# A change to a kernel

A Trainium2 kernel in Tile for eight cores. Each change is traced through the code before it is run; then its result is given, and at the end why.

## The inputs

From the reference program:

~~~python
D_MODEL = 1024
BATCH = 1
SEQ = 512
DEPTH = 2
LRU_WIDTH = D_MODEL
LRU_BLOCKS = 8
LRU_BLOCK = LRU_WIDTH // LRU_BLOCKS
CONV_WIDTH = 4
LRU_C = 8.0
FOX_HEADS = 16
FOX_HEAD_DIM = D_MODEL // FOX_HEADS
FOX_WIDTH = FOX_HEADS * FOX_HEAD_DIM
FOX_BLOCK = 128
MLSTM_HEADS = 8
MLSTM_HEAD_DIM = D_MODEL // MLSTM_HEADS
MLSTM_WIDTH = MLSTM_HEADS * MLSTM_HEAD_DIM
MLSTM_CHUNK = 64
N_BRANCHES = 3
PEER_HEADS = 8
PEER_TOPK = 16
N_KEYS = 128
N_EXPERTS = N_KEYS * N_KEYS
PEER_QDIM = 256
PEER_HALF = PEER_QDIM // 2
PEER_BLOCK = 64
NORM_EPS = 1e-6
IN_SIZES = (LRU_WIDTH, 3 * FOX_WIDTH, FOX_HEADS, 3 * MLSTM_WIDTH, 2 * MLSTM_HEADS, MLSTM_WIDTH, N_BRANCHES * D_MODEL)
IN_COLS = LRU_WIDTH + 3 * FOX_WIDTH + FOX_HEADS + 3 * MLSTM_WIDTH + 2 * MLSTM_HEADS + MLSTM_WIDTH + N_BRANCHES * D_MODEL
kernel_name = 'hybrid_rglru_fox_mlstm_peer'
~~~

The reference program's inputs, by name, type and shape, before any split over the cores:

~~~text
x: bfloat16 [1, 512, 1024]
norm1_w: bfloat16 [2, 1024]
w_in: bfloat16 [2, 1024, 11296]
lru_conv_w: bfloat16 [2, 4, 1024]
lru_conv_b: bfloat16 [2, 1024]
lru_wa: bfloat16 [2, 8, 128, 128]
lru_ba: bfloat16 [2, 1024]
lru_wx: bfloat16 [2, 8, 128, 128]
lru_bx: bfloat16 [2, 1024]
lru_lambda: bfloat16 [2, 1024]
fox_fgate_b: bfloat16 [2, 16]
mlstm_igate_b: bfloat16 [2, 8]
mlstm_fgate_b: bfloat16 [2, 8]
mlstm_norm_w: bfloat16 [2, 1024]
merge_gate_b: bfloat16 [2, 3072]
w_br_lru: bfloat16 [2, 1024, 1024]
w_br_fox: bfloat16 [2, 1024, 1024]
w_br_mlstm: bfloat16 [2, 1024, 1024]
w_out: bfloat16 [2, 1024, 1024]
norm2_w: bfloat16 [2, 1024]
peer_wq: bfloat16 [2, 1024, 2048]
peer_subkeys1: bfloat16 [2, 128, 128]
peer_subkeys2: bfloat16 [2, 128, 128]
peer_u: bfloat16 [2, 16384, 1024]
peer_v: bfloat16 [2, 16384, 1024]
final_norm_w: bfloat16 [1024]
~~~

## The kernel

This version passes the check below. Parts that the changes do not touch are left out, as marked.

~~~python
from contextlib import ExitStack
import concourse.bass as bass
from concourse import mybir
from concourse.kernels.custom_comms.mesh import tile_mesh_allgather_device, tile_mesh_alltoall_device
BF = mybir.dt.bfloat16
F16 = mybir.dt.float16
F32 = mybir.dt.float32
U32 = mybir.dt.uint32
ALU = mybir.AluOpType
AF = mybir.ActivationFunctionType
AX = mybir.AxisListType
G8 = [list(range(8))]
# ... lines 13 to 31 left out
def kernel(tc, ins, outs):
    nc = tc.nc
    V, A, PE, GP, SP = nc.vector, nc.scalar, nc.tensor, nc.gpsimd, nc.sync
    pid = SP.partition_id()
    pidv = V.partition_id()
    NLE, EXPT, GELU = "natural_log_exp_and_others", "exp_and_others", "gelu_apprx_tanh_and_others"
    HF = [slice(0, 32), slice(32, 64)]
    with (
        tc.sbuf_pool(name="const", bufs=1) as cp,
# ... lines 41 to 46 stand in the diff
            return pp.tile([128, 512 if dt == F32 else 1024], dt, name=name, tag="mm")
        def sm_ps(name, dt=F32):
            return pp.tile([128, 512 if dt == F32 else 1024], dt, name=name, tag="sm")
        BUFS = {"E1": 3, "P": 2, "PT": 2, "Et": 2}
        def tl(name, shape, dt, tag):
            return ap_.tile(list(shape), dt, name=name, tag=tag, bufs=BUFS.get(tag, 1))
        def big(name, shape=(128, 8, 1024), dt=BF):
            return wp.tile(list(shape), dt, name=name, tag="big", bufs=5)
        def after(dma, inst):
            tc.add_manual_dep(dma.ins, inst.ins.name,
                              mybir.DependencyInfo(mybir.DependencyClass.Sync, mybir.DependencyReason.SCHED_ONLY),
                              reason="order")
# ... lines 59 to 64 left out
        for i in range(4):
            SP.dma_start(out=x_sb[:, i, :], in_=ins["x"][0, i * 128:(i + 1) * 128, :])
        xo = tl("xo", [64, 1024], BF, "Et")
        for h in range(2):
            SP.dma_start(out=xo[HF[h], :], in_=ins["x"][0, bass.ds(256 * h + pid * 32, 32), :])
        rows = cp.tile([128, 128], BF, name="rows")
        V.memset(rows[:], 0.0)
        SP.dma_start(out=rows[58:64, :],
                     in_=ins["merge_gate_b"].rearrange("l (b c) -> (l b) c", b=3)[:, bass.ds(pid * 128, 128)])
        SEG = dict(lru=0, fq=1024, fk=2048, fv=3072, mq=4112, mk=5136, mv=6160, mo=7200,
                   g0=8224, g1=9248, g2=10272)
        WO = {s: i * 128 for i, s in enumerate(("lru", "fq", "fk", "mq", "mk", "mo", "g0", "g1", "g2", "fv", "mv", "g"))}
        def load_win(l, split=False):
# ... lines 78 to 80 left out
            vv = wt[:, 8 * WO["fv"]:8 * WO["fv"] + 2048].rearrange("p (k c) -> p k c", k=8)
            v["v"] = vv
            v["fv"], v["mv"] = vv[:, :, 0:128], vv[:, :, 128:256]
            wax = wt[:, 8 * 1536:8 * 1536 + 256].rearrange("p (a c) -> p a c", a=2)
            wgl = cp.tile([128, 8, 32], BF, name=f"wgl{l}", tag="wgl")
            def ld(s):
                return SP.dma_start(out=v[s], in_=wl[:, :, bass.ds(SEG[s] + pid * 128, 128)])
            SP.dma_start(out=wgl[:, :, 0:16], in_=wl[:, :, 4096:4112])
            SP.dma_start(out=wgl[:, :, 16:32], in_=wl[:, :, 7184:7200])
            wg = v["g"]
            V.memset(wg, 0.0)
            for c, off in ((0, bass.ds(2 * pidv, 1)), (32, bass.ds(1 + 2 * pidv, 1)),
                           (64, bass.ds(24 + pidv, 1)), (96, bass.ds(16 + pidv, 1))):
                V.tensor_copy(wg[:, :, c:c + 1], wgl[:, :, off])
            ld("lru")
            ld("fq")
# ... lines 97 to 103 stand in the diff
                    if m is not None:
                        after(d, m)
            if split:
                rest(segs[:3])
                return v, lambda m: rest(segs[3:], m)
            rest(segs)
            return v
        w_cur = load_win(0)
        for q, (r, src) in enumerate((
# ... lines 113 to 118 left out
            (A if q % 2 == 0 else GP).dma_start(out=rows[r:r + src.shape[0], :], in_=src)
        gbb = cp.tile([128, 2], BF, name="gbb")
        V.memset(gbb[:], 0.0)
        for p, src in ((0, ins["fox_fgate_b"][:, 0:1]), (32, ins["fox_fgate_b"][:, 1:2]),
                       (64, ins["mlstm_fgate_b"][:, :]), (96, ins["mlstm_igate_b"][:, :])):
            GP.dma_start(out=gbb[p:p + 1, :], in_=src.rearrange("l o -> o l"))
        identh = cp.tile([128, 128], F16, name="identh")
        identb = cp.tile([128, 128], BF, name="identb")
        for t in (identh, identb):
            GP.memset(t[:], 0.0)
            GP.affine_select(t[:], t[:], pattern=[[-1, 128]], compare_op=ALU.not_equal,
                             fill=1.0, base=0, channel_multiplier=1)
        onesb = cp.tile([128, 128], BF, name="onesb")
        V.memset(onesb[:], 1.0)
        maskb = cp.tile([128, 128], F16, name="maskb")
        GP.memset(maskb[:], 0.0)
        GP.affine_select(maskb[:], maskb[:], pattern=[[-1, 128]], compare_op=ALU.is_ge,
                         fill=-60000.0, base=0, channel_multiplier=1)
        mask01 = cp.tile([128, 128], F16, name="mask01")
        GP.memset(mask01[:], 1.0)
        GP.affine_select(mask01[:], mask01[:], pattern=[[1, 128]], compare_op=ALU.is_ge,
                         fill=0.0, base=0, channel_multiplier=-1)
        iota = cp.tile([128, 128], F16, name="iota")
        GP.iota(iota[:], pattern=[[1, 128]], base=0, channel_multiplier=0,
                allow_small_or_imprecise_dtypes=True)
        sel = tl("sel", [128, 16, 8, 16], F16, "C4")
# ... lines 145 to 153 stand in the diff
        V.memset(self_[32:33, 1, :], -1.0)
        V.memset(self_[64:65, 2, :], -1.0)
        V.memset(self_[96:97, 2, :], 1.0)
        selcol = cp.tile([128, 2], F32, name="selcol")
        V.memset(selcol[:], 0.0)
        V.memset(selcol[64:65, 0:1], -1.0)
        V.memset(selcol[96:97, 0:1], 1.0)
        V.memset(selcol[64:65, 1:2], 1.0)
        one11 = cp.tile([128, 1], F32, name="one11")
        V.memset(one11[:], 1.0)
        epsc = cp.tile([128, 1], F32, name="epsc")
        V.memset(epsc[:], EPS)
        tiny = cp.tile([128, 1], F32, name="tiny")
        V.memset(tiny[:], 1e-37)
        ones256 = onesb[:, 0:1].broadcast_to([128, 256])
# ... lines 169 to 171 left out
        ssq = cp.tile([128, 12], F32, name="ssq")
# ... lines 173 to 179 left out
        def scale(i):
            A.activation(ssq[:, 4 + i:5 + i], ssq[:, i:i + 1], AF.Ln, bias=epsc[:], scale=1.0 / 1024)
            A.activation(ssq[:, 8 + i:9 + i], ssq[:, 4 + i:5 + i], AF.Exp, scale=-0.5)
# ... lines 183 to 185 left out
        scale(0)
        stat(2)
        stat(3)
        for i in range(1, 4):
            scale(i)
        cps = sm_ps("cps", BF)
        PE.transpose(cps[:, 0:128], rows[:], identb[:])
        cols = cp.tile([128, 128], F32, name="cols")
# ... lines 194 to 200 left out
        tps = [(mm_ps if k % 2 == 0 else sm_ps)("tp", F16) for k in range(8)]
        for i in range(4):
            for k in range(8):
                PE.transpose(tps[k][:, i * 128:(i + 1) * 128], xs[:, i, k * 128:(k + 1) * 128], identh[:])
        for k in range(8):
            if k % 2 == 0 or k == 7:
                V.tensor_scalar(xnT[:, k, :], tps[k][:, 0:512], n1(0)[:, k:k + 1], None, ALU.mult)
            else:
                A.activation(xnT[:, k, :], tps[k][:, 0:512], AF.Copy, scale=n1(0)[:, k:k + 1])
        gb = cp.tile([128, 2], F32, name="gb")
        A.copy(gb[:], gbb[:])
        half = cp.tile([128, 16], F32, name="half")
# ... lines 213 to 219 left out
        lamt = cp.tile([128, 12], F32, name="lamt")
        lam = cols[:, 54:56]
        A.activation(lamt[:, 0:2], lam, AF.Abs)
        A.activation(lamt[:, 2:4], lamt[:, 0:2], AF.Exp, scale=-1.0)
# ... lines 224 to 226 left out
        kk = cp.tile([128, 4], F32, name="kk")
        V.tensor_scalar(kk[:, 0:2], lamt[:, 8:10], 4.0, None, ALU.mult)
        V.tensor_scalar(kk[:, 2:4], lamt[:, 8:10], -4.0, None, ALU.mult)
        tsel = cp.tile([128, 16], F32, name="tsel")
        V.tensor_reduce(tsel[:], sel[:, :, :, 0], axis=AX.X, op=ALU.add)
        tselh = cp.tile([128, 16], F16, name="tselh")
        V.tensor_copy(tselh[:], tsel[:])
        hmask = cp.tile([128, 8], F32, name="hmask")
        V.tensor_reduce(hmask[:], sel[:, :, :, 0].rearrange("p t h -> p h t"), axis=AX.X, op=ALU.add)
        xT = cp.tile([128, 8, 64], F32, name="xT")
        def own_x():
            xop = sm_ps("xop", BF)
            for k in range(8):
                PE.transpose(xop[:, k * 64:(k + 1) * 64], xo[:, k * 128:(k + 1) * 128], identb[0:64, 0:64])
            V.tensor_copy(xT[:].rearrange("p k t -> p (k t)"), xop[:, 0:512])
        class Rms:
            def __init__(self, wcol, out, sl=slice(0, 64)):
                self.wcol, self.out, self.sl, self.n = wcol, out, sl, sl.stop - sl.start
            def pre(self, ks=slice(0, 8)):
# ... lines 246 to 250 left out
                V.tensor_tensor(self.xw[:, ks, 0:n], xT[:, ks, sl],
                                self.wcol[:, ks].unsqueeze(2).broadcast_to([128, ks.stop - ks.start, n]), ALU.mult)
            def mm(self):
                n = self.n
                ps = sm_ps("rms")
                for k in range(8):
                    PE.matmul(ps[:, 0:n], lhsT=onesb[:], rhs=self.sq[:, k, 0:n], start=(k == 0), stop=(k == 7))
                rs = tl("rs", [128, 2, 64], F32, "rs")
                A.activation(rs[:, 0, 0:n], ps[:, 0:n], AF.Ln, bias=epsc[:], scale=1.0 / 1024)
                A.activation(rs[:, 1, 0:n], rs[:, 0, 0:n], AF.Exp, scale=-0.5)
                V.tensor_tensor(self.out, self.xw[:, :, 0:n], rs[:, 1:2, 0:n].broadcast_to([128, 8, n]), ALU.mult)
        UT = wp.tile([128, 16, 8, 128], BF, name="UT")
        def load_u(l, i):
# ... lines 264 to 276 stand in the diff
                    (V.tensor_copy if i % 2 == 0 else A.copy)(UT[:, i].rearrange("p k e -> p (k e)"), utp[:])
                    self.i += 1
        class Mixer:
            def __init__(self, l, w, xnT):
                self.l, self.w, self.xnT = l, w, xnT
                self.first = None
                self.scr = big(f"scr{l}", (128, 4096), F32)
                self.grow = self.scr[:, 0:2048].rearrange("p (j t) -> p j t", j=4)
                self.gz = self.grow[:, 1, :]
                self.lr = self.grow
                self.negc = self.scr[:, 2048:3072].rearrange("p (j t) -> p j t", j=2)
                self.Mb = self.scr[:, 3072:3584]
                self.og = self.scr[:, 3584:4096]
                self.zp = tl("zp", [128, 515], F32, "zp")
                V.memset(self.zp[:, 0:3], 0.0)
                self.lrx = tl("lrx", [128, 512], F32, "lrx")
                self.fqT = tl("fqT", [128, 512], F16, "fqT")
                self.fkT = tl("fkT", [128, 512], F16, "fkT")
                self.mqT = tl("mqT", [128, 512], F16, "mqT")
                self.mkT = tl("mkT", [128, 512], F16, "mkT")
                self.vx = tl("vx", [128, 4, 257], F16, "vx")
                V.memset(self.vx[:, :, 256:257], 1.0)
                self.xc = tl("xc", [128, 512], F32, "xc")
                self.xch = tl("xch", [128, 512], F16, "E1")
                self.yb = tl("yb", [128, 4, 128], F16, "E1")
                self.snd = tl("snd", [128, 8, 6, 64], F16, "A8")
                self.fst = tl("fst", [128, 4, 3, 2], F32, "fst")
                self.ss = tl("ss", [128, 2, 512], F32, "D4")
                self.col = tl("col", [128, 4, 5], F32, "col")
                self.Em = tl("Em", [128, 1280], F16, "C4")
                self.mst = tl("mst", [128, 4, 12], F32, "mst")
                self.mh = None
                self.mr = tl("mr", [128, 8], F32, "mr")
                self.mhh = None
                self.P, self.PT, self.sp, self.rp = {}, {}, {}, {}
            def proj(self, seg, h):
                ps = mm_ps("proj")
                for k in range(8):
                    m = PE.matmul(ps[:, 0:256], lhsT=self.w[seg][:, k, :], rhs=self.xnT[:, k, 256 * h:256 * h + 256],
# ... lines 316 to 319 left out
            def hs(self, h):
                return slice(256 * h, 256 * h + 256)
# ... lines 322 to 325 left out
            def p_fq(self, h):
                A.activation(self.fqT[:, self.hs(h)], self.proj("fq", h), AF.Copy, scale=0.125)
            def p_fk(self, h):
                V.tensor_copy(self.fkT[:, self.hs(h)], self.proj("fk", h))
            def p_mq(self, h):
                A.activation(self.mqT[:, self.hs(h)], self.proj("mq", h), AF.Copy, scale=128.0 ** -0.5)
            def p_mk(self, h):
                V.tensor_copy(self.mkT[:, self.hs(h)], self.proj("mk", h))
            def p_v(self, i):
                vps = mm_ps("vps")
                for k in range(8):
                    PE.matmul(vps[:, 0:256], lhsT=self.xnT[:, k, i * 128:(i + 1) * 128], rhs=self.w["v"][:, k, :],
# ... lines 338 to 343 left out
            def p_gate(self, b, h):
                A.activation(self.slot(3 + b, h), self.tok(self.proj(f"g{b}", h)), AF.Identity, bias=hgb(self.l, b), scale=0.5)
            def p_og(self, h):
                og = self.og[:, self.hs(h)]
                A.activation(og, self.proj("mo", h), AF.Tanh, scale=0.5)
                V.tensor_scalar(og, og, 1.0, hnw(self.l), ALU.add, ALU.mult)
            def g_chain(self, h):
# ... lines 351 to 354 left out
                A.activation(t, t, AF.Exp, scale=-1.0)
                A.activation(t, t, AF.Ln, bias=one11[:])
                V.scalar_tensor_tensor(t, gz, 0.0, t, ALU.min, ALU.subtract)
# ... lines 358 to 361 left out
            def conv(self, h):
                l, zp, hs = self.l, self.zp, self.hs(h)
                xc = self.xc[:, hs]
                o = 256 * h
                V.tensor_scalar(xc, zp[:, 3 + o:259 + o], cw(l, 3), cvec(0, l), ALU.mult, ALU.add)
                for k in range(3):
                    V.scalar_tensor_tensor(xc, zp[:, k + o:k + o + 256], cw(l, k), xc, ALU.mult, ALU.add)
            def lru_gates(self, h):
                hs = self.hs(h)
                A.copy(self.xch[:, hs], self.xc[:, hs])
                rp = self.rp[h] = mm_ps("rp")
                PE.matmul(rp[:, 0:256], lhsT=self.w["wa"], rhs=self.xch[:, hs], start=True, stop=True)
                PE.matmul(rp[:, 256:512], lhsT=self.w["wx"], rhs=self.xch[:, hs], start=True, stop=True)
            def lru_act(self, h):
                l, hs, lr, rp = self.l, self.hs(h), self.lr, self.rp[h]
                t3, l0, l1, l2 = self.lrx[:, hs], lr[:, 0, hs], lr[:, 1, hs], lr[:, 2, hs]
                A.activation(l0, rp[:, 0:256], AF.Tanh, bias=hba(l), scale=0.5)
                A.activation(l1, rp[:, 256:512], AF.Tanh, bias=hbx(l), scale=0.5)
                A.activation(l2, l0, AF.Exp, bias=kk[:, 2 + l:3 + l], scale=kk[:, 2 + l:3 + l])
                A.activation(l0, l0, AF.Tanh, bias=kk[:, l:l + 1], scale=kk[:, l:l + 1])
                V.tensor_tensor(t3, l2, l2, ALU.mult)
                V.scalar_tensor_tensor(t3, t3, 1.0, l0, ALU.add, ALU.mult)
                V.scalar_tensor_tensor(l1, l1, 1.0, self.xc[:, hs], ALU.add, ALU.mult)
            def lru_end(self, h):
                hs, lr, t3 = self.hs(h), self.lr, self.lrx[:, self.hs(h)]
                A.activation(t3, t3, AF.Ln, bias=tiny[:])
                A.activation(t3, t3, AF.Exp, scale=0.5)
# ... lines 389 to 393 left out
            def m_eps(self, h):
                hs = self.hs(h)
                eps_ = sm_ps("eps_")
                PE.matmul(eps_[:, 0:256], lhsT=self_[:, 2, :], rhs=self.grow[:, 3, hs], start=True, stop=True)
                V.tensor_tensor_scan(self.Mb[:, hs], ones256, eps_[:, 0:256], 0.0 if h == 0 else self.Mb[:, 255:256],
                                     ALU.mult, ALU.max)
            def m_col(self, h):
                colp = sm_ps("colp")
                for jj in range(2):
                    j = 2 * h + jj
                    PE.matmul(colp[:, 4 * jj:4 * jj + 2], lhsT=self.grow[:, 3, j * 128:(j + 1) * 128], rhs=selcol[:],
                              start=True, stop=True)
                    PE.matmul(colp[:, 4 * jj + 2:4 * jj + 3], lhsT=self.Mb[0:1, j * 128:(j + 1) * 128], rhs=one11[0:1, :],
# ... lines 407 to 410 left out
                A.activation(c[:, :, 4], c[:, :, 3], AF.Exp, scale=-1.0)
            EB = {0: [(0, [(0, 0, 0), (1, 1, 256)], 384)],
                  1: [(384, [(0, 2, 0), (1, 2, 256)], 512), (896, [(2, 2, 0), (3, 3, 256)], 384)]}
            def epos(self, j, i):
                for base, blks, _ in self.EB[i // 2]:
# ... lines 416 to 418 left out
            def m_sp(self, h):
                for gi, (base, blks, n) in enumerate(self.EB[h]):
                    sp = self.sp[gi] = sm_ps("sp")
                    for j, q0, o in blks:
                        w = (2 * h + 2 - q0) * 128
                        PE.matmul(sp[:, o:o + w], lhsT=self.mkT[:, j * 128:(j + 1) * 128],
                                  rhs=self.mqT[:, q0 * 128:q0 * 128 + w], start=True, stop=True)
            def m_E(self, h):
                for gi, (base, blks, n) in enumerate(self.EB[h]):
                    Et = tl("Et", [128, 512], F32, "Et")
                    for j, q0, o in blks:
                        w = (2 * h + 2 - q0) * 128
                        A.activation(Et[:, o:o + w], self.Mb[:, q0 * 128:q0 * 128 + w], AF.Exp,
                                     bias=self.col[:, j, 0:1], scale=-1.0)
                    E = self.Em[:, base:base + n]
                    V.scalar_tensor_tensor(E, Et[:, 0:n], 1.0, self.sp[gi][:, 0:n], ALU.min, ALU.mult)
# ... lines 435 to 438 left out
            def m_nps(self, h):
# ... lines 440 to 442 left out
                nps = sm_ps("nps")
                for ii in range(2):
                    i = 2 * h + ii
                    for j in range(i + 1):
                        e = self.epos(j, i)
                        PE.matmul(nps[:, 129 * ii:129 * ii + 129], lhsT=self.Em[:, e:e + 128], rhs=self.vx[:, j, 128:257],
# ... lines 449 to 454 left out
                V.tensor_tensor(mh[:, 2 * h:2 * h + 2, :], n3[:, :, 0:128], m2[:, :, 1:2].broadcast_to([128, 2, 128]), ALU.mult)
# ... lines 456 to 458 left out
            def m_ln(self, h):
                mst, mh, mr = self.mst, self.mh, self.mr
                A.activation(mr[:, 2 * h:2 * h + 2], mst[:, 2 * h:2 * h + 2, 9], AF.Ln, bias=epsc[:])
                A.activation(mr[:, 4 + 2 * h:6 + 2 * h], mr[:, 2 * h:2 * h + 2], AF.Exp, scale=-0.5)
                if self.mhh is None:
                    self.mhh = tl("mhh", [128, 4, 128], F16, "mhh")
                for i in (2 * h, 2 * h + 1):
                    V.tensor_scalar(self.mhh[:, i, :], mh[:, i, :], mst[:, i, 8:9], mr[:, 4 + i:5 + i],
                                    ALU.subtract, ALU.mult)
            def m_out(self, h):
                mtp = sm_ps("mtp", F16)
                for i in range(2):
                    PE.transpose(mtp[:, i * 128:(i + 1) * 128], self.mhh[:, 2 * h + i, :], identh[:])
                V.tensor_tensor(self.slot(2, h), self.tok(mtp[:, 0:256]), self.tok(self.og[:, self.hs(h)]), ALU.mult)
            def f_negc(self, h):
                hs = self.hs(h)
                ncp = sm_ps("ncp")
                for x in range(2):
                    PE.matmul(ncp[:, 256 * x:256 * x + 256], lhsT=self_[:, x, :], rhs=self.grow[:, 3, hs], start=True, stop=True)
                A.copy(self.negc[:, :, hs], ncp[:].rearrange("p (x t) -> p x t", x=2))
            def f_S(self, qt):
                n = (qt + 1) * 128
                fst = self.fst[:, qt]
                for x in range(2):
                    S = mm_ps("S")
                    hp = slice(64 * x, 64 * x + 64)
                    PE.matmul(S[:, 0:n], lhsT=self.fqT[hp, qt * 128:n], rhs=self.fkT[hp, 0:n], start=True, stop=False)
                    PE.matmul(S[:, n - 128:n], lhsT=identh[:], rhs=maskb[:], start=False, stop=True)
# ... lines 487 to 489 left out
            def f_E(self, qt):
# ... lines 491 to 493 left out
                for x in range(2):
                    A.activation(P[:, x, 0:n], self.ss[:, x, 0:n], AF.Exp, bias=fst[:, 1, x:x + 1],
                                 accum_out=fst[:, 2, x:x + 1])
                V.reciprocal(fst[:, 0, :], fst[:, 2, :])
            def f_T(self, qt):
                n = (qt + 1) * 128
                ptp = sm_ps("ptp", F16)
                for x in range(2):
                    for j in range(qt + 1):
                        PE.transpose(ptp[:, x * n + j * 128:x * n + (j + 1) * 128], self.P[qt][:, x, j * 128:(j + 1) * 128],
# ... lines 504 to 506 left out
            def f_O(self, qt):
                n = (qt + 1) * 128
                op = sm_ps("op")
                for x in range(2):
                    for j in range(qt + 1):
                        PE.matmul(op[:, 64 * x:64 * x + 64], lhsT=self.PT[qt][:, x * n + j * 128:x * n + (j + 1) * 128],
                                  rhs=self.vx[:, j, 64 * x:64 * x + 64], start=(j == 0), stop=(j == qt))
                V.tensor_tensor(self.yb[:, qt, :].rearrange("p (x d) -> p x d", x=2),
                                op[:, 0:128].rearrange("p (x d) -> p x d", x=2),
                                self.fst[:, qt, 0, :].unsqueeze(2).broadcast_to([128, 2, 64]), ALU.mult)
            def f_Y(self, qt):
                ytp = sm_ps("ytp", F16)
                PE.transpose(ytp[:, 0:128], self.yb[:, qt, :], identh[:])
                r0 = 4 * (qt % 2)
                V.tensor_copy(self.snd[:, r0:r0 + 4, 1, HF[qt // 2]], ytp[:, 0:128].rearrange("p (r j) -> p r j", r=4))
            def whole(self, us):
                seq(self, us, "g0 lru0 g1 lru1")
                own_x()
                seq(self, us, """gch0 conv0 fq0 gch1 conv1 fk0 fix0 fix1 mq0 mk0 lrug0 v0 eps0 negc0 v1 lrug1
                    EXPT lact0 og0 S0 col0 lact1 og1 sp0 NLE E0 eps1 negc1 S1 mE0 fq1 T0 E1 lend0 fk1 mq1 nps0 O0 T1
                    lend1 mk1 Y0 col1 O1 ln0 v2 S2 sp1 Y1 v3 E2 mout0 lout0 S3 mE1 gate00 gate01 T2 E3 lout1
                    gate10 gate11 T3 nps1 O2 gate20 O3 Y2 ln1 gate21 u Y3 mout1""")
            def part1(self, us, hook1, hook2):
                seq(self, us, "g0 lru0 fq0")
                hook1()
                seq(self, us, "gch0 conv0 fk0 v0")
                hook2()
                seq(self, us, """fix0 v1 lrug0 mq0 eps0 negc0 EXPT lact0 og0 mk0 S0 col0 sp0 E0 gate00 S1 mE0 gate10 T0
                    E1 gate20 nps0""")
            def part2(self, us):
                seq(self, us, """g1 lru1 NLE gch1 O0 T1 fq1 conv1 fk1 fix1 lend0 Y0 mq1 O1 mk1 eps1 negc1 ln0 v2 lrug1 Y1
                    EXPT lact1 og1 NLE v3 mout0 lout0 S2 col1 sp1 u E2 S3 mE1 gate01 T2 E3 gate11 T3 lend1 nps1 O2
                    gate21 O3 Y2 ln1 lout1 u Y3 mout1""")
        def seq(m, us, text):
            names = dict(g=m.p_g, lru=m.p_lru, fq=m.p_fq, fk=m.p_fk, mq=m.p_mq, mk=m.p_mk, v=m.p_v, og=m.p_og,
                         gch=m.g_chain, fix=m.g_fix, conv=m.conv, lrug=m.lru_gates, lact=m.lru_act, lend=m.lru_end,
                         lout=m.lru_out, eps=m.m_eps, col=m.m_col, sp=m.m_sp, mE=m.m_E, nps=m.m_nps, ln=m.m_ln,
                         mout=m.m_out, negc=m.f_negc, S=m.f_S, E=m.f_E, T=m.f_T, O=m.f_O, Y=m.f_Y)
            for t in text.split():
                if t in ("EXPT", "NLE"):
                    preload(EXPT if t == "EXPT" else NLE)
                elif t == "u":
                    us.go(1)
                elif t.startswith("gate"):
                    m.p_gate(int(t[4]), int(t[5]))
                else:
                    names[t[:-1]](int(t[-1]))
        class Vphase:
            def __init__(self, l, act, wrc, vt):
                self.l, self.act, self.wrc, self.vt = l, act, wrc, vt
            def coef(self, hh, groups=(0, 1, 2, 3)):
                for i4 in groups:
                    s4 = slice(4 * i4, 4 * i4 + 4)
                    wv_ = self.wrc[hh][:, :, s4, :].rearrange("p r i t -> p i r t")
                    V.tensor_tensor(wv_, self.act[:].rearrange("p i (r t) -> p i r t", r=8)[:, s4, :, HF[hh]],
                                    wv_, ALU.mult)
                if 3 not in groups:
                    return
                self.ysn = tl("ysn", [128, 8, 8, 32], F16, "D4")
            def k(self, hh, k):
                vp = mm_ps("vp")
                for i in range(16):
                    m = PE.matmul(vp[:, 0:256], lhsT=self.vt[i // 8][:, i % 8, k * 128:(k + 1) * 128],
                              rhs=self.wrc[hh][:, :, i, :], start=(i == 0), stop=(i == 15))
                (V.tensor_copy if k % 2 == 0 else A.copy)(
                    self.ysn[:, :, k, :], vp[:, 0:256].rearrange("p (r t) -> p r t", r=8))
                return m
            def send(self):
# ... lines 575 to 577 left out
            def red(self, hh):
                yp = sm_ps("yp")
                for r in range(8):
                    PE.matmul(yp[:, 0:256], lhsT=identh[:], rhs=self.yrc[:, r].rearrange("p k t -> p (k t)"),
                              start=(r == 0), stop=(r == 7))
                V.tensor_tensor(xT[:, :, HF[hh]], xT[:, :, HF[hh]],
                                yp[:, 0:256].rearrange("p (k t) -> p k t", k=8), ALU.add)
        def final_half(hh, rms, fT):
            ob = tl("ob", [32, 1024], BF, "Et")
            fp = sm_ps("fp", BF)
            for k in range(8):
                PE.transpose(fp[0:32, k * 128:(k + 1) * 128], fT[:, k, :], identb[:])
            V.tensor_copy(ob[:, 0:512], fp[0:32, 0:512])
            A.copy(ob[:, 512:1024], fp[0:32, 512:1024])
            og_ = big(f"og{hh}", (32, 8, 1024))
            tile_mesh_allgather_device(tc, og_[:], ob[:], "R p f -> S p R f", replica_groups=G8)
            SP.dma_start(out=outs[0][0, 256 * hh:256 * hh + 256, :].rearrange("(r t) d -> t r d", r=8), in_=og_[:])
        def load_merge(l, dep):
            wbr = []
            for nme in ("w_br_lru", "w_br_fox", "w_br_mlstm", "w_out"):
                t = big(f"{nme}_{l}")
                for q in range(4):
                    d = SP.dma_start(out=t[:, 2 * q:2 * q + 2, :],
                                     in_=ins[nme][l].rearrange("(k p) c -> p k c", p=128)[:, 2 * q:2 * q + 2, :])
                    if dep is not None:
                        after(d, dep)
                wbr.append(t)
            return wbr[:3], wbr[3]
        def load_sub(l):
            t = tl("subn", [128, 2, 128], BF, "subn")
            SP.dma_start(out=t[:, 0, :], in_=ins["peer_subkeys1"][l])
# ... lines 609 to 615 stand in the diff
            if l == 0:
                wbr, wo = load_merge(0, None)
                subn = load_sub(0)
                for i in range(12):
                    load_u(0, i)
                mix.whole(us)
            else:
                subn = load_sub(1)
                mix.part2(us)
# ... lines 625 to 630 left out
            sbp = sm_ps("sbp", BF)
            for j in range(2):
                PE.transpose(sbp[:, j * 128:(j + 1) * 128], subn[:, j, :], identb[:])
            V.tensor_copy(subT[:].rearrange("p j n -> p (j n)"), sbp[:, 0:256])
            wq = [wp.tile([128, 8, 1024], BF, name=f"wq0_{l}", tag="win"), big(f"wq1_{l}")]
            us.go(8 if l == 0 else 8)
# ... lines 637 to 641 left out
            for b in range(3):
                mps = [mm_ps("mp")]
                mps.append(mm_ps("mp") if b == 2 else mps[0])
                for j in range(8):
                    for k in range(8):
                        mp = mps[j // 4]
                        m = PE.matmul(mp[:, j * 64:(j + 1) * 64], lhsT=wbr[b][:, k, j * 128:(j + 1) * 128],
                                      rhs=rcv[:, k, b, :], start=(k == 0), stop=(k == 7))
                        if b == 0 and j == 0 and k == 0:
                            for hf in range(2):
                                for q in range(4):
                                    after(SP.dma_start(out=wq[hf][:, 2 * q:2 * q + 2, :],
                                                       in_=ins["peer_wq"][l].rearrange("(k p) c -> p k c", p=128)[
                                                           :, 2 * q:2 * q + 2, hf * 1024:(hf + 1) * 1024]), m)
                        if k == 7 and j % 4 == 3 and b == 2:
                            js = slice(j - 3, j + 1)
# ... lines 658 to 666 left out
            us.go(1 if l == 0 else 2)
            hown = tl("hown", [128, 8, 64], F16, "hown")
            r2 = Rms(n2(l), hown[:])
            xps = [mm_ps("xp"), mm_ps("xp")]
            for jh in range(2):
                xp = xps[jh]
                ks = slice(4 * jh, 4 * jh + 4)
                for j in range(4):
                    for k in range(8):
                        PE.matmul(xp[:, j * 64:(j + 1) * 64], lhsT=wo[:, k, (4 * jh + j) * 128:(4 * jh + j + 1) * 128],
# ... lines 677 to 680 left out
            us.go(1)
            r2.mm()
            us.go(16)
# ... lines 684 to 687 left out
            qps = [sm_ps("qp"), sm_ps("qp")]
            for hw in range(2):
                for hf in range(2):
                    for h in range(4 * hw, 4 * hw + 4):
                        c = (h % 4) * 256 + hf * 128
                        for k in range(8):
                            PE.matmul(qps[hf][:, h * 64:(h + 1) * 64], lhsT=wq[hw][:, k, c:c + 128],
                                      rhs=hown[:, k, :], start=(k == 0), stop=(k == 7))
            sps = [sm_ps("s1p"), sm_ps("s2p")]
            for hf in range(2):
                (V.tensor_copy if hf == 0 else A.copy)(
                    qT[:, hf], qps[hf][:].rearrange("p (h t T) -> p T t h", h=8, T=4))
            for hf in range(2):
                for T in range(4):
                    PE.matmul(sps[hf][:, T * 128:(T + 1) * 128], lhsT=qT[:, hf, T].rearrange("p t h -> p (t h)"),
                              rhs=subT[:, hf, :], start=True, stop=True)
            vsrc = ins["peer_v"][l].rearrange("(i p) d -> p i d", p=128)
            act = big(f"act{l}", (128, 16, 512), F16)
            wrb = big(f"wr{l}", (128, 2, 8, 16, 32), F16)
            vt = [big(f"v{j}_{l}") for j in range(2)]
            wsnb = big(f"wsn{l}", (128, 2, 8, 16, 8, 4), F16)
# ... lines 709 to 717 stand in the diff
                V.match_replace(tr1[:], v1[:, T, 0:8], s1, NEG)
# ... lines 719 to 725 stand in the diff
            V.tensor_tensor(cand[:, :, 0:64].rearrange("p T (a b) -> p T a b", a=4),
                            v1[:, :, 0:4].unsqueeze(3).broadcast_to([128, 4, 4, 16]),
                            v2[:].unsqueeze(2).broadcast_to([128, 4, 4, 16]), ALU.add)
            V.tensor_tensor(cand[:, :, 64:100].rearrange("p T (a b) -> p T a b", a=12),
                            v1[:, :, 4:16].unsqueeze(3).broadcast_to([128, 4, 12, 3]),
                            v2[:, :, 0:3].unsqueeze(2).broadcast_to([128, 4, 12, 3]), ALU.add)
            ct = tl("ct", [128, 4, 16], F32, "ct")
            for T in range(4):
                cr = tl("cr", [128, 100], F32, "mqT")
                V.max(ct[:, T, 0:8], cand[:, T, :])
                V.match_replace(cr[:], ct[:, T, 0:8], cand[:, T, :], NEG)
                V.max(ct[:, T, 8:16], cr[:])
            b16 = lambda a: a.broadcast_to([128, 4, 16])
            sm = tl("sm", [128, 8, 4, 16], F32, "mh")
            z = tl("z", [128, 8, 4], F32, "z")
            V.tensor_tensor(sm[:, 0], ct[:], b16(ct[:, :, 0:1]), ALU.subtract)
            V.tensor_tensor(sm[:, 2], v1[:], b16(v1[:, :, 0:1]), ALU.subtract)
            V.scalar_tensor_tensor(z[:, 2, :], v1[:, :, 0], -1.0, v1[:, :, 0], ALU.mult, ALU.max)
            V.scalar_tensor_tensor(z[:, 3, :], v2[:, :, 0], -1.0, v2[:, :, 0], ALU.mult, ALU.max)
            V.tensor_tensor(z[:, 2, :], z[:, 2, :], z[:, 3, :], ALU.add)
            V.tensor_tensor(z[:, 2, :], z[:, 2, :], sm[:, 0, :, 15], ALU.subtract)
            V.tensor_tensor(z[:, 4, :], ct[:, :, 15], v2[:, :, 0], ALU.subtract)
# ... lines 748 to 809 stand in the diff
                for j in range(2):
                    PE.matmul(rows3[:, 64 + j * 64 + T * 16:64 + j * 64 + T * 16 + 16], lhsT=zh[:, j, T, :],
# ... lines 812 to 832 stand in the diff
            wrc = [wrb[:, 0], wrb[:, 1]]
            wsn = [wsnb[:, 0], wsnb[:, 1]]
            def w_mm(t, pa):
                hh, tt = t // 8, t % 8
                wps = mm_ps("wps")
                for T in range(4):
                    PE.matmul(wps[:, T * 128:(T + 1) * 128], lhsT=pa[0][:, T, :], rhs=pa[1][:, T, :], start=True, stop=True)
                A.copy(wsn[hh][:, :, :, tt, :].rearrange("p c i T -> p (c i) T"),
                       wps[:].rearrange("p (T ci) -> p ci T", T=4))
                if tt == 7:
                    tile_mesh_alltoall_device(tc, wrc[hh].rearrange("p r i t -> p r (i t)"),
# ... lines 844 to 882 stand in the diff
            vph.coef(1)
            for k in range(3):
                vph.k(1, k)
            vph2 = Vphase(l, act, wrc, vt)
            vph2.yrc = yA
            preload(NLE)
            vph2.red(0)
            if l == 0:
# ... lines 891 to 896 left out
            vph.k(1, 3)
# ... lines 898 to 902 left out
                        tc, xnT[:, :, 256 * h:256 * h + 256].rearrange("p k (r t) -> p k r t", r=8), xown[:, :, HF[h]],
                        "R p k t -> S p k R t", replica_groups=G8)
                ag(0)
            else:
                vph.k(1, 4)
                final_half(0, rr[0], fTs[0])
            for k in range(4 if l == 0 else 5, 8):
# ... lines 910 to 916 stand in the diff
                    rr[1].pre()
                def rmsb():
                    rr[1].mm()
                    ag(1)
                mix.part1(us_next, redb, rmsb)
            else:
                vph.red(1)
# ... lines 924 to 926 left out
~~~

## The check

Each version is built for the chip and then run in the instruction-level simulator with its race detector on. The run must end, and the outputs must be finite and agree with the reference within bounds. A version can fail by a data race, a semaphore race, a deadlock, NaN or inf, wrong values, a read of memory that it has not written, or a refusal by the build. The simulator fills memory that was never written with NaN and refuses most reads of bytes that still belong to an earlier tile. Tile gives a tile its slot at its first write; tiles of one tag take their slots in the order in which the code first writes them, while other ready work may be reordered; a deadlock over slots is found when the kernel is built. The race detector takes semaphore waits and drains, with what follows from them, as order. Queue order serves between TensorE's matmuls and transposes, except in the row-tile case below; on another engine it does not order a compute instruction's write after an earlier compute instruction's read, whatever the distance. It also counts as data races, when nothing orders them, two engines on one PSUM bank and 32-partition quadrant, reads included; two matmuls from different row tiles of one tiling mode into one bank and quadrant; and two Pool instructions in which different Q7 cores both read or both write the same 16 partitions, the cores being counted from each operand's start partition. A wait on an engine's compute instruction covers its earlier compute instructions. Most reads of SBUF or PSUM bytes last written under another tensor's name are refused, padding included.

## Change 1, to the kernel above

~~~diff
--- before.py
+++ after.py
@@ -41,6 +41,7 @@
         tc.sbuf_pool(name="wts", bufs=1) as wp,
         tc.sbuf_pool(name="act", bufs=1) as ap_,
         tc.psum_pool(name="ps", bufs=4) as pp,
+        tc.tile_pool(name="dr", bufs=1, space=bass.MemoryType.DRAM) as dp,
         tc.manual_schedule(engines={mybir.EngineType.PE, mybir.EngineType.Activation, mybir.EngineType.SP}),
     ):
         def mm_ps(name, dt=F32):
@@ -97,7 +98,7 @@
             SP.dma_start(out=wax[:, 0, :], in_=ins["lru_wa"][l, 0])
             SP.dma_start(out=wax[:, 1, :], in_=ins["lru_wx"][l, 0])
             v["wa"], v["wx"] = wax[:, 0, :], wax[:, 1, :]
-            segs = ("fk", "fv", "mv", "mq", "mk", "mo", "g0", "g1", "g2") if l else ("fk", "mo", "fv", "mv", "g0", "mq", "mk", "g1", "g2")
+            segs = ("fk", "fv", "mv", "mq", "mk", "mo", "g0", "g1", "g2") if l else ("fk", "mq", "mk", "fv", "mv", "mo", "g0", "g1", "g2")
             def rest(ss, m=None):
                 for s in ss:
                     d = ld(s)
@@ -145,9 +146,6 @@
         GP.memset(sel[:], 0.0)
         GP.affine_select(sel[:], sel[:], pattern=[[-8, 16], [-1, 8], [0, 16]],
                          compare_op=ALU.not_equal, fill=1.0, base=0, channel_multiplier=1)
-        sel2 = cp.tile([128, 8, 8, 16], F16, name="sel2")
-        GP.tensor_copy(sel2[0:64], sel[0:64, 0:8])
-        GP.tensor_copy(sel2[64:128], sel[64:128, 8:16])
         self_ = cp.tile([128, 3, 128], F32, name="selrows")
         V.memset(self_[:], 0.0)
         V.memset(self_[0:1, 0, :], -1.0)
@@ -264,13 +262,13 @@
             return SP.dma_start(out=UT[:, i].rearrange("p k e -> p (k e)"),
                                 in_=ins["peer_u"][l][i * 128:(i + 1) * 128, :])
         class Ustream:
-            def __init__(self, end):
-                self.i, self.end = 0, end
+            def __init__(self, end, od):
+                self.i, self.end, self.od = 0, end, od
             def go(self, n):
                 for _ in range(n):
-                    i = self.i
-                    if i >= self.end:
+                    if self.i >= self.end:
                         return
+                    i = self.od[self.i]
                     utp = mm_ps("utp", BF)
                     for k in range(8):
                         PE.transpose(utp[:, k * 128:(k + 1) * 128], UT[:, i, k, :], identb[:])
@@ -609,7 +607,7 @@
             SP.dma_start(out=t[:, 1, :], in_=ins["peer_subkeys2"][l])
             return t
         mix = Mixer(0, w_cur, xnT)
-        us_next = Ustream(12)
+        us_next = Ustream(12, list(range(16)))
         for l in range(2):
             w = w_cur
             us = us_next
@@ -709,9 +707,14 @@
             v1 = tl("v1", [128, 4, 16], F32, "v1")
             v2 = tl("v2", [128, 4, 16], F32, "v2")
             i1 = tl("i1", [128, 4, 16], U32, "i1")
+            sT = [[sps[j][:, T * 128:(T + 1) * 128] for T in range(4)] for j in range(2)]
             for T in range(4):
-                s1 = sps[0][:, T * 128:(T + 1) * 128]
-                s2 = sps[1][:, T * 128:(T + 1) * 128]
+                V.max(v2[:, T, 0:8], sT[1][T])
+            sc = tl("sc", [128, 4, 128], F32, "Et")
+            V.tensor_tensor(sc[:], sps[1][:].rearrange("p (T n) -> p T n", T=4),
+                            v2[:, :, 0:1].broadcast_to([128, 4, 128]), ALU.subtract)
+            for T in range(4):
+                s1, s2 = sT[0][T], sT[1][T]
                 tr1 = tl("tr1", [128, 128], F32, "mkT")
                 tr2 = tl("tr2", [128, 128], F32, "fqT")
                 V.max(v1[:, T, 0:8], s1)
@@ -719,7 +722,6 @@
                 V.max(v1[:, T, 8:16], tr1[:])
                 V.max_index(i1[:, T, 0:8], v1[:, T, 0:8], s1)
                 V.max_index(i1[:, T, 8:16], v1[:, T, 8:16], tr1[:])
-                V.max(v2[:, T, 0:8], s2)
                 V.match_replace(tr2[:], v2[:, T, 0:8], s2, NEG)
                 V.max(v2[:, T, 8:16], tr2[:])
             cand = tl("cand", [128, 4, 100], F32, "vx")
@@ -748,62 +750,63 @@
             V.scalar_tensor_tensor(z[:, 5, :], z[:, 2, :], -(2.0 ** -19), z[:, 4, :], ALU.mult, ALU.add)
             V.tensor_tensor(sm[:, 5], b16(z[:, 5, :].unsqueeze(2)), v1[:], ALU.subtract)
             V.tensor_scalar(sm[:, 5], sm[:, 5], 1.0, None, ALU.min)
-            sc = tl("sc", [128, 4, 128], F32, "Et")
-            V.tensor_tensor(sc[:], sps[1][:].rearrange("p (T n) -> p T n", T=4),
-                            v2[:, :, 0:1].broadcast_to([128, 4, 128]), ALU.subtract)
+            scf = sc[:].rearrange("p T n -> p (T n)")
+            A.activation(scf, scf, AF.Exp)
+            erd = dp.tile([128, 512], F32, name=f"erd{l}")
+            SP.dma_start(out=erd[:], in_=scf)
+            erdv = erd[:].rearrange("(t h) n -> h t n", h=8)
+            o8 = us.od[0]
+            erb = [wrb[:].rearrange("p a r i t -> p (a r i t)").bitcast(F32).rearrange("p (s n) -> p s n", n=512),
+                   UT[:, o8:o8 + 8].rearrange("p s k e -> p s (k e)").bitcast(F32)]
+            def er_load(j):
+                for x in range(16):
+                    SP.dma_start(out=erb[j][8 * x:8 * x + 8], in_=erdv[:, 8 * j:8 * j + 8])
+            er_load(0)
             def load_v(j, m):
                 for q in range(4):
                     after(SP.dma_start(out=vt[j][:, 2 * q:2 * q + 2, :],
                                        in_=vsrc[:, 8 * j + 2 * q:8 * j + 2 * q + 2, :]), m)
-            up_ = [None]
-            def u_tile(i, part=0):
-                if us.i <= i + 1:
-                    us.end = 16
-                    us.go(i + 2 - us.i)
-                up = up_[0] = mm_ps("up") if part < 2 else up_[0]
-                for k in ((0, 1, 2, 3, 4, 5, 6, 7), (0, 1, 2, 3), (4, 5, 6, 7))[part]:
+            up_, un = [None], [0]
+            def u_run(n):
+                for _ in range(n):
+                    q, k = un[0] // 8, un[0] % 8
+                    un[0] += 1
+                    i = us.od[q]
+                    if k == 0:
+                        if us.i <= q + 1:
+                            us.end = 16
+                            us.go(q + 2 - us.i)
+                        up_[0] = mm_ps("up")
+                    up = up_[0]
                     m = PE.matmul(up[:], lhsT=UT[:, i, k, :], rhs=hnT[:, k, :], start=(k == 0), stop=(k == 7))
-                if part == 1:
-                    return
-                if i == 0:
-                    if l == 0:
-                        for ii in range(12, 16):
-                            after(load_u(0, ii), m)
-                    load_v(0, m)
-                A.activation(act[:, i, :], up[:], AF.Gelu_apprx_tanh)
+                    if k == 7:
+                        if q == 0:
+                            if l == 0:
+                                for ii in range(12, 16):
+                                    after(load_u(0, ii), m)
+                            load_v(0, m)
+                        A.activation(act[:, i, :], up[:], AF.Gelu_apprx_tanh)
+                return m
             preload(GELU)
-            ui = 0
-            while ui < 6:
-                u_tile(ui)
-                ui += 1
+            u_run(40)
             preload(NLE)
-            ehl = tl("ehl", [128, 2, 512], F16, "xc")
-            elo = tl("elo", [128, 512], F16, "mkT")
-            scf = sc[:].rearrange("p T n -> p (T n)")
-            A.activation(scf, scf, AF.Exp)
             A.activation(sm[:, 6], sm[:, 5], AF.Exp)
             A.activation(sm[:, 1], sm[:, 0], AF.Exp)
             A.activation(sm[:, 3], sm[:, 2], AF.Exp)
-            for hh, hp in enumerate((slice(0, 64), slice(64, 128))):
-                A.activation(ehl[hp, hh, :], scf[hp, :], AF.Copy, scale=4096.0)
-                V.scalar_tensor_tensor(elo[hp, :], scf[hp, :], 4096.0, ehl[hp, hh, :], ALU.mult, ALU.subtract)
-                SP.dma_start(out=ehl[slice(64, 128) if hh == 0 else slice(0, 64), hh, :], in_=elo[hp, :])
             preload(GELU)
             V.tensor_reduce(z[:, 0, :], sm[:, 1], axis=AX.X, op=ALU.add)
             V.reciprocal(z[:, 1, :], z[:, 0, :])
             V.tensor_tensor(sm[:, 4], sm[:, 3], b16(z[:, 1, :].unsqueeze(2)), ALU.mult)
-            V.tensor_scalar(sm[:, 5], sm[:, 6], 4096.0, None, ALU.mult)
             V.tensor_copy(sm[:, 7], i1[:])
             zz = tl("zz", [128, 4096], mybir.dt.uint8, "C4")
             zq = zz[:, 0:2048].bitcast(F32).rearrange("p (T n) -> p T n", T=4)
             zh = zz[:, 2048:4096].bitcast(F16).rearrange("p (j T n) -> p j T n", j=2, T=4)
-            hm = hmask[:].unsqueeze(1).unsqueeze(3).broadcast_to([128, 4, 8, 16])
-            for o, j in ((zq, 5), (zh[:, 0], 4), (zh[:, 1], 7)):
-                V.tensor_tensor(o.rearrange("p T (h k) -> p T h k", h=8),
-                                sm[:, j].unsqueeze(2).broadcast_to([128, 4, 8, 16]), hm, ALU.mult)
-            for _ in range(3):
-                u_tile(ui)
-                ui += 1
+            hm = hmask[:].unsqueeze(1).unsqueeze(2).broadcast_to([128, 4, 16, 8])
+            for o, j in ((zq, 6), (zh[:, 0], 4), (zh[:, 1], 7)):
+                V.tensor_tensor(o.rearrange("p T (k h) -> p T k h", h=8),
+                                sm[:, j].unsqueeze(3).broadcast_to([128, 4, 16, 8]), hm, ALU.mult)
+            m_u = u_run(24)
+            er_load(1)
             rows3 = sm_ps("rows3")
             for T in range(4):
                 PE.matmul(rows3[:, T * 16:T * 16 + 16], lhsT=zq[:, T, :], rhs=tsel[:], start=True, stop=True)
@@ -812,21 +815,15 @@
                               rhs=tselh[:], start=True, stop=True)
             rw = tl("rw", [128, 3, 4, 16], F32, "rw")
             V.tensor_copy(rw[:].rearrange("p j T t -> p (j T t)"), rows3[:, 0:192])
-            er_last, pair = [None], [None]
-            def er_mm(t):
-                er = sm_ps("er")
-                er_last[0] = PE.matmul(er[:], lhsT=sel2[:, t % 8].rearrange("p h k -> p (h k)"), rhs=ehl[:, t // 8, :],
-                          start=True, stop=True)
-                ec = tl("ec", [128, 512], F16, "E1")
-                A.activation(ec[:], er[:], AF.Copy, scale=1.0 / 4096)
-                return er, ec
-            def p_mm(t, er, ec):
+            pair = [None]
+            def p_mm(t):
                 if t % 2 == 0:
                     pair[0] = tl("Pm", [128, 2, 4, 128], F16, "P"), tl("Am", [128, 2, 4, 128], F16, "PT")
                 Pm, Am = pair[0][0][:, t % 2], pair[0][1][:, t % 2]
+                er = erb[t // 8][:, t % 8]
                 for T in range(4):
-                    V.scalar_tensor_tensor(Pm[:, T, :], er[:, T * 128:(T + 1) * 128], rw[:, 0, T, t:t + 1],
-                                           ec[:, T * 128:(T + 1) * 128], ALU.is_ge, ALU.mult)
+                    e = er[:, T * 128:(T + 1) * 128]
+                    V.scalar_tensor_tensor(Pm[:, T, :], e, rw[:, 0, T, t:t + 1], e, ALU.is_ge, ALU.mult)
                     (V if T < 2 else GP).tensor_scalar(Am[:, T, :], iota[:], rw[:, 2, T, t:t + 1], rw[:, 1, T, t:t + 1],
                                                        ALU.is_equal, ALU.mult)
                 return Pm, Am
@@ -844,39 +841,32 @@
                                               wsn[hh].rearrange("p c i t T -> p c (i t T)"), replica_groups=G8)
             vph = Vphase(l, act, wrc, vt)
             vk = 0
-            while ui < 10:
-                u_tile(ui)
-                ui += 1
-            ers = [er_mm(0), er_mm(1)]
-            pa = p_mm(0, *ers[0])
-            load_v(1, er_last[0])
+            load_v(1, m_u)
             if l == 0:
                 w_cur, win_rest = load_win(1, True)
-            for t in range(16):
-                if t == 10:
-                    vph.coef(0, (0, 1, 2))
-                if t < 14:
-                    ers.append(er_mm(t + 2))
-                nxt = p_mm(t + 1, *ers[t + 1]) if t < 15 else None
-                if l == 0 and t == 9:
-                    win_rest(er_last[0])
-                if t < 12:
-                    u_tile(10 + t // 2, 1 + t % 2)
-                if t == 11:
-                    vph.coef(0, (3,))
-                if t >= 12:
-                    vph.k(0, vk)
-                    vk += 1
-                w_mm(t, pa)
-                pa = nxt
+            with tc.manual_schedule(engines={mybir.EngineType.DVE}):
+                pa = p_mm(0)
+                for t in range(16):
+                    nxt = p_mm(t + 1) if t < 15 else None
+                    if t < 12:
+                        m = u_run(6 if t % 3 == 0 else 5)
+                        if l == 0 and t == 9:
+                            win_rest(m)
+                    else:
+                        vph.k(0, vk)
+                        vk += 1
+                    if t in (10, 11):
+                        vph.coef(0, (0, 1) if t == 10 else (2, 3))
+                    w_mm(t, pa)
+                    pa = nxt
             if l == 0:
-                for i in range(8):
-                    after(load_u(1, i), er_last[0])
+                for i in range(8, 16):
+                    after(load_u(1, i), m)
             while vk < 8:
                 m = vph.k(0, vk)
                 vk += 1
                 if l == 0 and vk == 5:
-                    for i in range(8, 16):
+                    for i in range(8):
                         after(load_u(1, i), m)
             vph.send()
             yA = vph.yrc
@@ -910,7 +900,7 @@
                 vph.k(1, k)
             vph.send()
             if l == 0:
-                us_next = Ustream(16)
+                us_next = Ustream(16, list(range(8, 16)) + list(range(8)))
                 mix = Mixer(1, w_cur, xnT)
                 def redb():
                     vph.red(1)
~~~

### Trace

1. Hunks in order.
 - A DRAM pool `dp` (bufs=1) is added.
 - Layer 0's `segs` order changes, and `split` uses only layer 1's order.
 - `sel2` is removed (2 KiB per partition).
 - `Ustream` gains an order list `od`: identity for layer 0, `list(range(8, 16)) + list(range(8))` for layer 1.
 - `v2`'s first maxima and `sc` (tag "Et") move ahead of the top-k loop.
 - The PE broadcast of exp(sc) (`ehl`, `elo`, `er_mm`) becomes a store to `erd` and 32 loads into `erb`, which views `wrb` and eight `UT` slots as F32.
 - `u_tile` becomes `u_run`, counted in matmuls.
 - `zq`/`zh` change from (h k) to (k h).
 - `p_mm` reads `erb`.
 - The main loop is put under DVE manual order, and `coef(0)` is split as (0, 1) at t=10 and (2, 3) at t=11.
 - The layer-1 `load_u` order is swapped.

2. `segs`: the same nine names are loaded, so every `v[s]` still gets its DMA. Layer 1's `rest(segs[:3])` is unchanged.

3. Moved `V.max(v2[:, T, 0:8], sT[1][T])`: it writes `v2[:, :, 0]` for all four T before `sc` subtracts it. `match_replace(tr2, v2[:, T, 0:8], ...)` follows later. `sc` takes one PSUM input, and the Trainium skill allows a VectorE instruction one PSUM tensor input. Closed.

4. Layout: row p of `scf` is t*8+h, by `qT ... "p (t h)"`. `erdv` is [h, t, n]. `er_load(j)` puts erdv[:, 8j:8j+8], shape [8, 8, 512], on partitions 8x..8x+7 for x=0..15, so partition k*8+h holds head h. `zq` is now "(k h)" with `hm` broadcast [128,4,16,8] and `sm` [128,4,16,1]. The matmul with `tsel` gives output row k*8+h, column t. The two agree. The factor 4096 is gone from both the threshold (`sm[:, 6]` used directly) and the compared value.

5. Sizes: `wrb` has 2·8·16·32 = 8192 F16, which is 4096 F32, or 8 slots of 512. `UT[:, o8:o8+8]` has 8·1024 BF, also 8 slots of 512 F32. Are the bytes read under the name that wrote them? `er_load` writes through views of the same tiles that `p_mm` reads, so they are.

6. Is `UT[o8:o8+8]` free when `er_load(1)` overwrites it? `u_run(40)` and `u_run(24)` make 64 matmuls, q=0..7, whose slots are `od[0..7]`: 0..7 in layer 0 and 8..15 in layer 1, exactly the overwritten ones. Their PE readers come earlier in the code, so Tile's tracked dependencies make the DMA wait.

7. Is `wrb` still being read when the alltoall at w_mm(7) lands? `p_mm(7)`, the last reader of `erb[0]`, is coded at t=6, before `w_mm(7)`. The helper's body is not printed. On this core the destination dependency is visible to Tile through the same tile; peers' writes rest on the helper's own handshake, as they did for a recycled slot.

8. Tag "big", bufs=5: `wr` is now first written before `v0`, `act`, `v1` and `wsn`. The slots of the three `w_br` tiles, `w_out` and `wq1` have their last readers earlier in the code, so five slots serve five tiles. SP's `er_load(0)` waits only for the Exp on `scf`, which precedes the u matmuls in ACT order. No cycle shows.

9. Rings "P" and "PT", bufs=2: `p_mm(4)` at t=3 needs the pair of t=0,1, last read by `w_mm(1)`, which is coded earlier. With DVE in code order every wait points backward.

10. Count of u matmuls in the loop: t%3==0 gives 6 (t=0,3,6,9), the others 5. Cumulative: t=0 6, t=1 11, t=5 32, t=9 54, t=10 59, t=11 64. Added to 64, `un` is 70 after t=0, 123 after t=10 and 128 after t=11. All 128 matmuls are issued.

11. Does `coef(0)` find `act` complete? `act[:, i, :]` is written only at k==7, with i = `us.od[q]`. After t=10, un=123: q=14 ended at 120 and q=15 has had k=0..2. So `act[:, od[0..14]]` is written and `act[:, od[15]]` is not.
 - Layer 0: od[15]=15. Groups (0, 1) read i=0..7, all written. Groups (2, 3) run at t=11 after un=128. Closed for layer 0.
 - Layer 1: od = 8..15, 0..7, so od[14]=6 and od[15]=7. At t=10 `coef(0, (0, 1))` runs i4=1, s4=slice(4, 8), and reads `act[:, 4:8]`, i=7 included. The only write of `act[:, 7, :]` comes from q=15, k=7, inside `u_run(5)` at t=11.

12. Could scheduling save this read? The `tensor_tensor` in `coef` precedes the ACT write in the code, so Tile records a write after a read: the Gelu write waits for the DVE read. DVE is also listed for manual order here. The read therefore always comes first. `act1` is a fresh "big" tile whose slot held an earlier tile (a merge weight or a wq half), and no other line writes `act[:, 7]` in layer 1. The read hits bytes that still belong to that earlier tile.

13. Remaining places.
 - `load_u(1, 8..15)` is after `m` and overwrites slots 8..15, whose last layer-0 matmul is un=127.
 - `load_u(1, 0..7)` overwrites `erb[1]` after `p_mm(15)`, coded at t=14.
 - Layer 1's transposes take 8..15 first, matching that load order.
 - `up` stays open across trips in its own bank, so no `first_mm` elsewhere clears its bits.

14. Weighing: layer 0 shows no fault in the printed lines. In layer 1, on every schedule, group 1 of `coef(0)` at t=10 reads `act[:, 7]` one trip before its first write. The forecast is a refused read of another tile's bytes.

Verdict before the run: it reads memory that it has not written, or goes out of bounds (chance of passing: 4 in 100).

### Result

The version read memory that it had not written, or went out of bounds.

~~~text
concourse.bass_interp.WorkerFailure: Worker process crashed during simulation: 2 (exit code 1), 3 (exit code 1), 5 (exit code 1), 6 (exit code 1), 7 (exit code 1)
Worker 2 raised RuntimeError: Attempt to read data for sbuf tensor act1_3700 (id: 188) accessed memory that's potentially conflicting with
- rcv1_3093 (line 55, id: 177)
(The other workers' errors are in this exception's `raised`, and on stderr.)
~~~

## Trying a fix

Steps 11 and 12 found this fault: the message's `act1_3700` is layer 1's `act`, whose column 7 still holds bytes of `rcv1_3093` when `coef(0, (0, 1))` runs at t=10. The message corrects step 11's supposed occupant. Group order must follow `od`.

~~~diff
--- before.py
+++ after.py
@@ -857,5 +857,5 @@
                         vk += 1
                     if t in (10, 11):
-                        vph.coef(0, (0, 1) if t == 10 else (2, 3))
+                        vph.coef(0, (0, 1) if (t == 10) == (l == 0) else (2, 3))
                     w_mm(t, pa)
                     pa = nxt
~~~

Layer 0 keeps its order. In layer 1, t=10 reads `act[:, 8:16]`, finished by un=64, and t=11 reads `act[:, 0:8]` after un=128. `ysn` is only named one trip earlier; its first write stays in `vph.k` at t=12, so its slot order holds. No tile or space is added. The remaining risk is a later fault, such as a race over `erb` or wrong values, that the crash in layer 1 hid. Chance of passing: 82 in 100.

The patched version passed the check.

The run confirms the cure: the patched version passed, though it was not run on a chip. In layer 1 groups 2, 3 now go first, and every row of `act` is written before its read. Nothing of the change is given up, and no other printed call needs mending. "step 11's supposed occupant" is wrong: the guess, "a merge weight or a wq half", stands in step 12. The message names no column; that it is 7 comes from the code.

## Why change 1 failed

The deciding rule, a refused read of bytes that still belong to an earlier tile, comes from the stated check. Before the change both layers took the rows in the order 0..15. `coef(0, (0, 1, 2))` at t=10 read rows 0..11, and rows up to 14 were complete by t=9; group 3 waited for t=11.

On a chip (not run) the code places this read before the row's Gelu write, so stale data would enter layer 1's coefficients: real harm.

The trace in hindsight. The forecast was right, and step 11 decided it. Step 12 is false where it says the slot held "a merge weight or a wq half": the message names `rcv1`. Step 8 is false in the same way, "slots of the three `w_br` tiles, `w_out` and `wq1`", because one of the five held `rcv1`; its allocation stands in left-out lines. Its "waits only for the Exp on `scf`" is also too narrow: `er_load(0)` reads `erd`, so it waits for the store to `erd` as well, and for the release of the slot that `wr` takes. None of these slips touches the cause. Step 7 leans on the unprinted alltoall helper. The patched version has the same `erb`, `wrb` and UT reuse and the same "P" and "PT" rings, so its pass bears out steps 6, 7 and 9 for the simulator alone.

To carry over. When a change alters the order in which slices are produced, in one layer or in all, recount for each layer which slices are written at every partial consumer that picks them by fixed index.
